# A change to a kernel

A Trainium2 kernel in Tile. Each change is traced through the code before it is run; then its result is given, and at the end why.

## The inputs

From the reference program:

~~~python
D_MODEL = 1024
BATCH = 1
SEQ = 2048
DEPTH = 1
N_META = 16
GRID_W = 64
Q_BLOCK = 128
ROPE_THETA = 10000.0
MLA_HEADS = 4
Q_LORA = 256
KV_LORA = 128
NOPE_DIM = 128
ROPE_DIM = 64
V_DIM = 128
QK_DIM = NOPE_DIM + ROPE_DIM
GQA_HEADS = 4
GQA_KV_HEADS = 2
GQA_DIM = 128
AXIAL_HALF = GQA_DIM // 2
MLA_WIDTH = MLA_HEADS * V_DIM
GQA_WIDTH = GQA_HEADS * GQA_DIM
MIX_WIDTH = MLA_WIDTH + GQA_WIDTH
IN_SPLITS = (Q_LORA, KV_LORA, ROPE_DIM, GQA_HEADS * GQA_DIM, GQA_KV_HEADS * GQA_DIM, GQA_KV_HEADS * GQA_DIM)
IN_COLS = sum(IN_SPLITS)
IN_OFFSETS = tuple(int(o) for o in np.cumsum(IN_SPLITS)[:-1])
N_EXPERTS = 32
TOP_K = 4
D_FF = D_MODEL
SWIGLU_LIMIT = 7.0
SWIGLU_ALPHA = 1.702
RMS_EPS = 1e-6
LN_EPS = 1e-5
DEEPNORM_ALPHA = (2.0 * DEPTH) ** 0.25
DEEPNORM_BETA = (8.0 * DEPTH) ** -0.25
kernel_name = 'hymba_mla_axialgqa_moe_deepnorm_encoder'
_drawn_inputs = setup_inputs
def setup_inputs(seed: int = 0) -> dict:
    key = jax.random.key(seed)
    ks = jax.random.split(key, 28)
    f32 = jnp.float32
    def nrm(k, shape, scale):
        return jax.random.normal(k, shape, f32) * scale
    def gain(k, shape):
        return 1.0 + 0.05 * jax.random.normal(k, shape, f32)
    Dp = DEPTH
    return {
        'x': jax.random.normal(ks[0], (BATCH, SEQ, D_MODEL), f32),
        'meta_tokens': nrm(ks[1], (N_META, D_MODEL), 1.0),
        'ln_emb_g': gain(ks[2], (D_MODEL,)),
        'ln_emb_b': nrm(ks[3], (D_MODEL,), 0.02),
        'w_in': nrm(ks[4], (Dp, D_MODEL, IN_COLS), D_MODEL ** -0.5),
        'g_q_a': gain(ks[5], (Dp, Q_LORA)),
        'w_q_b': nrm(ks[6], (Dp, Q_LORA, MLA_HEADS * QK_DIM), Q_LORA ** -0.5),
        'g_kv_a': gain(ks[7], (Dp, KV_LORA)),
        'w_kv_b': nrm(ks[8], (Dp, KV_LORA, MLA_HEADS * (NOPE_DIM + V_DIM)), KV_LORA ** -0.5),
        'g_q_gqa': gain(ks[9], (Dp, GQA_DIM)),
        'g_k_gqa': gain(ks[10], (Dp, GQA_DIM)),
        'g_o_mla': gain(ks[11], (Dp, MLA_WIDTH)),
        'g_o_gqa': gain(ks[12], (Dp, GQA_WIDTH)),
        'w_o': nrm(ks[13], (Dp, MIX_WIDTH, D_MODEL), DEEPNORM_BETA * MIX_WIDTH ** -0.5),
        'ln1_g': gain(ks[14], (Dp, D_MODEL)),
        'ln1_b': nrm(ks[15], (Dp, D_MODEL), 0.02),
        'w_router': nrm(ks[16], (Dp, D_MODEL, N_EXPERTS), D_MODEL ** -0.5),
        'b_router': nrm(ks[17], (Dp, N_EXPERTS), 0.01),
        'w_gate_up': nrm(ks[18], (Dp, N_EXPERTS, D_MODEL, 2 * D_FF), D_MODEL ** -0.5),
        'b_gate_up': nrm(ks[19], (Dp, N_EXPERTS, 2 * D_FF), 0.02),
        'w_down': nrm(ks[20], (Dp, N_EXPERTS, D_FF, D_MODEL), DEEPNORM_BETA * D_FF ** -0.5),
        'b_down': nrm(ks[21], (Dp, N_EXPERTS, D_MODEL), 0.02),
        'ln2_g': gain(ks[22], (Dp, D_MODEL)),
        'ln2_b': nrm(ks[23], (Dp, D_MODEL), 0.02),
    }
def setup_inputs(seed=0):
    import zlib
    import numpy as np
    out = dict(_drawn_inputs(seed))
    spreads = {}
    factors = {'b_router': 3.597, 'b_gate_up': 8.0, 'b_down': 6.418, 'ln2_b': 2.913}
    for name, (base, spread) in spreads.items():
        noise = np.random.default_rng([zlib.crc32(name.encode()), seed]).standard_normal(out[name].shape)
        drawn = base * np.exp(spread * noise) if base else spread * noise
        out[name] = __import__('jax').numpy.asarray(drawn.astype(out[name].dtype))
    for name, factor in factors.items():
        out[name] = (out[name] * factor).astype(out[name].dtype)
    return out
~~~

## The kernel

This version passes the check below. Parts that the changes do not touch are left out, as marked.

~~~python
import math
from contextlib import ExitStack
from functools import partial
from itertools import cycle
import numpy as np
import concourse.bass as bass
import concourse.tile as tile
from concourse import mybir
from concourse.bass import ds
from concourse.masks import make_identity
from concourse._compat import with_exitstack
F32 = mybir.dt.float32
F32R = mybir.dt.float32r
BF16 = mybir.dt.bfloat16
I32 = mybir.dt.int32
U32 = mybir.dt.uint32
AF = mybir.ActivationFunctionType
OP = mybir.AluOpType
AX = mybir.AxisListType
DRAM = bass.MemoryType.DRAM
PSUM = bass.MemoryType.PSUM
D = 1024
S = 2048
NM = 16
L = S + NM
NB = S // 128
H = 4
ROPE = 64
COLS = 1472
NE = 32
ALPHA = 2.0 ** 0.25
RMS_EPS = 1e-6
LN_EPS = 1e-5
# ... lines 34 to 37 left out
MLA_SCALE = 192.0 ** -0.5
GQA_SCALE = 128.0 ** -0.5
SAFE = 60.0
TS = S + 128
OB = 256
# ... lines 43 to 48 stand in the diff
    def cs(pos, dim):
        e = (-np.arange(0, dim, 2, dtype=np.float32) / np.float32(dim)).astype(np.float64)
        inv = np.power(10000.0, e).astype(np.float32)
        a = (pos.astype(np.float32)[:, None] * inv[None, :]).astype(np.float64)
        return np.cos(a).astype(np.float32), np.sin(a).astype(np.float32)
    pos = np.concatenate([np.arange(NM, L), np.arange(NM)])
    row = np.concatenate([np.repeat(np.arange(S // 64), 64), np.full(NM, -1)])
    col = np.concatenate([np.tile(np.arange(64), S // 64), np.arange(NM)])
    c1, s1 = cs(pos, 64)
    cr, sr = cs(row, 64)
    cc, sc = cs(col, 64)
    return np.ascontiguousarray(np.concatenate(
        [c1, c1, -s1, s1, cr, cr, cc, cc, -sr, sr, -sc, sc], axis=1))
class K:
    pass
def bcast(ap, n, parts=128):
    return bass.AP(tensor=ap.tensor, offset=ap.offset, ap=[[0, parts], [1, n]])
def col_view(ap, c):
    return bass.AP(tensor=ap.tensor, offset=ap.offset, ap=[[1, 128], [128, c]])
def setup(k, tc, ctx):
    nc = tc.nc
    k.tc, k.nc = tc, nc
    k.const = ctx.enter_context(tc.tile_pool(name="const", bufs=1))
    k.dram = ctx.enter_context(tc.tile_pool(name="dram", bufs=1, space=DRAM))
# ... lines 73 to 76 left out
    k.h_d = d("h_d", [S, D])
# ... lines 78 to 87 left out
    k.ones = k.const.tile([128, 128], F32, name="ones")
    nc.vector.memset(k.ones, 1.0)
    k.h1_d = d("h1_d", [S + 128, D])
    k.acc_d = d("acc_d", [S + 128, D])
    k.tbl_d = [d(f"tbl{i}", [NE * TS, 2]) for i in range(4)]
    k.ms = k.const.tile([128, NB // 4, 2, 4], F32, name="ms")
    k.flag = k.const.tile([1, 1], I32, name="flag")
    k.gshift = k.const.tile([128, 1], F32, name="gshift")
def split(k, hi, lo, src):
    k.nc.scalar.copy(hi, src)
    k.nc.vector.tensor_sub(lo, src, hi)
def rsqrt(k, *args):
    for _ in rsqrt_steps(k, *args):
        pass
def rsqrt_steps(k, pool, r, v, n, eps, name):
    nc = k.nc
    P, m = r.shape
    t = pool.tile([128, 2, 8], F32, name=name)
    w, y = t[:P, 0, :m], t[:P, 1, :m]
    nc.vector.tensor_scalar(w, v, 1.0 / n, eps, op0=OP.mult, op1=OP.add)
    nc.scalar.activation(y, w, AF.Sqrt)
    yield
    nc.vector.reciprocal(r, y)
    nc.vector.tensor_mul(w, w, r)
    nc.vector.tensor_mul(w, w, r)
    nc.vector.tensor_scalar(w, w, -0.5, 1.5, op0=OP.mult, op1=OP.add)
    nc.vector.tensor_mul(r, r, w)
def ln_stats(k, pool, src, P, name):
    nc = k.nc
    st = pool.tile([128, 2, 6], F32, name=name + "st")
    for i in range(2):
        nc.vector.bn_stats(st[:P, i], src[:P, i * 512:(i + 1) * 512])
    mv = pool.tile([128, 4], F32, name=name + "mv")
    nc.vector.bn_aggr(mv[:P, 0:2], st[:P].rearrange("p a b -> p (a b)"))
    rsqrt(k, pool, mv[:P, 2:3], mv[:P, 1:2], 1, LN_EPS, name + "rs")
    nc.vector.scalar_tensor_tensor(mv[:P, 3:4], mv[:P, 0:1], -1.0, mv[:P, 2:3], op0=OP.mult, op1=OP.mult)
    return mv
# ... lines 125 to 129 left out
def phase1(k, a):
    tc, nc = k.tc, k.nc
    with ExitStack() as ctx:
        wp = ctx.enter_context(tc.tile_pool(name="p1w", bufs=1))
        sb = ctx.enter_context(tc.tile_pool(name="p1s", bufs=2))
        ps = ctx.enter_context(tc.tile_pool(name="p1p", bufs=2, space=PSUM))
        lng = wp.tile([128, D], F32, name="lng")
        lnb = wp.tile([128, D], F32, name="lnb")
# ... lines 138 to 146 left out
        spare = cycle([("gh", [128, 3, 256], F32R, 2), ("gl", [128, 3, 256], F32R, 2), ("ev", [128, 2, 256], F32, 2),
                       ("sqt", [128, 2, 256], F32R, 2), ("rt", [128, 6, 128], F32, 1), ("rtt", [128, 6, 128], F32, 1)])
        wraw = {}
        def raw(n):
            name, shape, dtype, bufs = next(spare)
# ... lines 152 to 163 left out
        def load_b():
            qb = []
            for t in range(2):
                qb.append(sb.tile([128, 3, 256], F32R, name=("gh", "gl")[t]).rearrange("p a b -> p (a b)").bitcast(F32))
                nc.sync.dma_start(qb[t], a.w_q_b[0, t * 128:(t + 1) * 128, :])
            kv = []
            for t in range(2):
                kv.append(sb.tile([128, 2, 256], (F32, F32R)[t], name=("ev", "sqt")[t]).rearrange("p a b -> p (a b)").bitcast(F32))
# ... lines 172 to 197 left out
        def norm(B_):
            P, x = B_.P, B_.x
            mv = ln_stats(k, sb, x, P, "l0")
# ... lines 201 to 212 left out
                pt = ps.tile([128, 4, 128], F32, name="tr")
# ... lines 214 to 217 left out
        def z(B_, c):
# ... lines 219 to 221 left out
            pz = ps.tile([128, 512], F32, name="z", bufs=4)
# ... lines 223 to 228 left out
        def rot(B_, dst, src, mla, nh):
# ... lines 230 to 236 left out
            mv, m2v = [t[:P, :nh * w].rearrange("p (h w) -> p h w", w=w) for t in (m, m2)]
# ... lines 238 to 247 left out
        def low(B_):
            P, st = B_.P, sb.tile([128, 8], F32, name="st")
            B_.st = st
            pz = z(B_, 0)
# ... lines 252 to 268 left out
            pt = ps.tile([128, 4, 128], F32, name="tr")
# ... lines 270 to 278 left out
        def gqa_q(B_):
            P, st = B_.P, B_.st
# ... lines 281 to 283 left out
            pz = z(B_, 1)
# ... lines 285 to 290 left out
        def gqa_kv(B_):
            P, st, t0 = B_.P, B_.st, B_.t0
            pz = z(B_, 2)
# ... lines 294 to 305 left out
        def gqa_t(B_):
            P, t0 = B_.P, B_.t0
# ... lines 308 to 311 left out
                pt = ps.tile([128, 4, 128], F32, name="tr")
# ... lines 313 to 320 left out
        def val(B_, G):
            P, off, t0 = B_.P, B_.off, B_.t0
# ... lines 323 to 340 left out
        def qr_t(B_):
            P, t0 = B_.P, B_.t0
            pt = ps.tile([128, 4, 128], F32, name="tr")
# ... lines 344 to 349 left out
        def pair(G, t0, meta):
            n = G.n
            m = 1 if meta else 2
            def norms(h, sqt):
                pn = ps.tile([128, 512], F32, name="z", bufs=4)
                pv = pn.rearrange("p (a n) -> p a n", a=2)[:, :m, :n]
                nc.tensor.matmul(pv[:16], ones_r, sqt[:, :m, :n], start=True, stop=True)
                c = (t0 // 256) * H + h
                nc.vector.tensor_reduce(nn[:, :m, c:c + 1].rearrange("p a c -> p (a c)"), pv[:1], axis=AX.X, op=OP.max)
            last = None
            for h in range(H):
# ... lines 361 to 378 left out
                last = h, sqt
# ... lines 380 to 408 left out
        first = {0: z(blocks[0], 0)}
# ... lines 410 to 418 left out
        G = None
        rest = lambda: None
        for b in range(NB + 1):
            B_ = blocks[b]
            if b % 2 == 0:
                G = K()
# ... lines 425 to 431 left out
            rest = lambda: None
# ... lines 433 to 447 left out
            if b % 2 or B_.meta:
                rest = pair(G, (b - b % 2) * 128, B_.meta)
        gqa_t(B_)
        rest()
        rm = sb.tile([128, 2], F32, name="st")
        nc.vector.tensor_reduce(rm, rn, axis=AX.X, op=OP.max)
        pt = ps.tile([128, 4, 128], F32, name="tr")
# ... lines 455 to 464 left out
        gm = sb.tile([128, 8], F32, name="st")
# ... lines 466 to 470 left out
KC = [(i * 128, 128) for i in range(NB)] + [(S, MP)]
def row_max(k, sb, ps, buf):
    tc, nc = k.tc, k.nc
    flag = nc.values_load(k.flag[0:1, 0:1], min_val=0, max_val=1)
    with tc.If(flag != 0):
        for h in range(H):
            part = {}
            for i, (nm, src, n) in enumerate((("k", k.kn_d[h], L), ("q", k.qn_d[h], S), ("kr", k.kr_d, L),
                                              ("qr", k.qr_d[h], S))):
                rows = 64 if "r" in nm else 128
# ... lines 481 to 506 left out
def attention(k, a, pre):
    tc, nc = k.tc, k.nc
    with ExitStack() as ctx:
        ld = ctx.enter_context(tc.tile_pool(name="ald", bufs=2))
        sb = ctx.enter_context(tc.tile_pool(name="asb", bufs=2))
        kv = ctx.enter_context(tc.tile_pool(name="akv", bufs=1))
        rp = ctx.enter_context(tc.tile_pool(name="arp", bufs=1))
        ps = ctx.enter_context(tc.tile_pool(name="aps", bufs=2, space=PSUM))
# ... lines 515 to 588 left out
        def scores(u, i):
            st = ps.tile([128, 2, 512], F32, name="s")
            cs = KC[2 * i:2 * i + 2]
# ... lines 592 to 600 left out
            pf = sb.tile([128, 2, 512], F32, name="pf", bufs=3)
# ... lines 602 to 642 left out
        def finish(u):
# ... lines 644 to 666 left out
            row = (u.h if u.mla else H + u.h) * 128
            cs = slice(u.c * 512, u.c * 512 + 512)
# ... lines 669 to 689 left out
        for n, u in enumerate(units):
            key = (u.mla, u.h if u.mla else u.h // 2)
            if key not in heads:
# ... lines 693 to 698 left out
                else:
                    first = load_q(u) + ks[:2] + vs[:1]
# ... lines 701 to 715 left out
        late = {}
        go = rp.tile([128, 2 * H], F32, name="go")
        warm = ld.tile([1, 1], F32, name="warm")
        with tc.manual_schedule():
            first = [f() for f in first]
# ... lines 721 to 727 left out
        parts, done, end = {}, [], iter(())
# ... lines 729 to 750 left out
def big(pool, i, dtype=F32):
    t = pool.tile([128, BIG], F32R, name=f"big{i % 4}")
    return t if dtype == F32R else t.bitcast(dtype)
class Ahead:
    def __init__(self, k, a, pool):
        self.pool = pool
        self.k, self.a, self.raw, self.w = k, a, {}, []
        self.ssq = pool.tile([128, 512], F32, name="ssq")
# ... lines 759 to 784 left out
def project(k, a, pre):
# ... lines 786 to 794 left out
    k.r.spare = k.big.tile([128, 1], F32, name="spare")
    k.r.bias = k.const.tile([128, 16, NE], F32, name="biasT")
# ... lines 797 to 800 left out
    with ExitStack() as ctx:
        wp = ctx.enter_context(tc.tile_pool(name="ow", bufs=1))
        sb = ctx.enter_context(tc.tile_pool(name="os", bufs=2))
        ps = ctx.enter_context(tc.tile_pool(name="op", bufs=2, space=PSUM))
# ... lines 805 to 815 left out
        rs = wp.tile([128, NB // 4 * 8], F32, name="urs")
# ... lines 817 to 848 left out
        before = wp.tile([128, 128], BF16, name="before")
        nc.vector.tensor_scalar(before, diff, 0.0, None, op0=OP.is_gt)
# ... lines 851 to 854 left out
        ln = {}
        for n, src in (("g", a.ln1_g), ("b", a.ln1_b)):
            ln[n] = pre.pool.tile([128, D], F32, name="wor", bufs=2)
# ... lines 858 to 862 left out
        bdr = sb.tile([128, D], F32, name="at")
# ... lines 864 to 867 left out
            zero = sb.tile([128, D], F32, name="at")
# ... lines 869 to 876 left out
        class P:
            def rows(self, t):
# ... lines 879 to 890 left out
        def add(x, g):
            t, n, grp = g // 4, g // 2 % 2, g % 2
            ns = slice(n * 512, n * 512 + 512)
            if g == 0:
                x.r = sb.tile([128, 2, D], F32, name="r", bufs=3)
                x.st = sb.tile([128, 2, 2, 6], F32, name="l1st")
                x.mv = sb.tile([128, 2, 4], F32, name="l1mv")
# ... lines 898 to 905 left out
        def norm(x):
            root = rsqrt_steps(k, sb, x.mv[:, :x.nt, 2], x.mv[:, :x.nt, 1], 1, LN_EPS / ALPHA ** 2, "l1rs")
# ... lines 908 to 912 left out
            for t in range(x.nt):
                for ns in (slice(0, 512), slice(512, D)) if x.nt == 1 else (slice(0, D),):
                    nc.scalar.activation(x.r[:, t, ns], x.r[:, t, ns], AF.Identity, bias=x.mv[:, t, 3:4],
                                         scale=x.mv[:, t, 2:3])
# ... lines 917 to 926 left out
                pt = ps.tile([128, 4, 128], F32, name="tr")
# ... lines 928 to 993 left out
            pg = ps.tile([128, 4, 128], F32, name="tr")
# ... lines 995 to 998 left out
        def base(x, t, queue=nc.sync):
            at = sb.tile([128, D], F32, name="at")
# ... lines 1001 to 1006 left out
        def order(x):
# ... lines 1008 to 1027 left out
        groups = [(i, 2) for i in range(0, NB - 2, 2)] + [(NB - 2, 1), (NB - 1, 1)]
        xs = []
        u, raw = u0, pre.load_u(1)
        z = None
        for p, (t0, nt) in enumerate(groups):
# ... lines 1033 to 1040 left out
            last = norm(y) if y else iter(())
# ... lines 1042 to 1046 left out
            else:
                add(y, 4 * y.nt - 1)
            next(last, None)
            if t0 and t0 % 4 == 0:
                rms(t0 // 4)
# ... lines 1052 to 1054 left out
            next(last, None)
            if more:
                nu[2](1)
                u, h = nu, pre.load_h(sb, t0 // 2 + 1, "ht")
                if t0 + 4 < NB:
                    raw = pre.load_u(t0 // 2 + 2)
            next(last, None)
            if z:
                base(z, 0)
            if p == 0:
                add(x, 0)
                add(x, 2)
                mix(x, 3)
            mix(x, 1)
            if p:
                add(x, 0)
            add(x, 1)
            next(last, None)
# ... lines 1073 to 1085 left out
            if p:
                add(x, 2)
            if nt > 1:
                add(x, 3)
# ... lines 1090 to 1092 left out
            if nt > 1:
                mix(x, 5)
                add(x, 4)
# ... lines 1096 to 1099 left out
            if nt > 1:
                mix(x, 6)
                add(x, 5)
# ... lines 1103 to 1107 left out
            if nt > 1:
                mix(x, 7)
                add(x, 6)
            z = y
        rest = norm(y)
        mix(x, 0)
        add(y, 3)
        next(rest)
        mix(x, 1)
        for _ in rest:
            pass
        add(x, 0)
        add(x, 1)
        base(z, 0)
        base(z, 1)
        with tc.manual_schedule():
            rest = norm(x)
            mix(x, 2)
            turn(y, 0)
            add(x, 2)
            mix(x, 3)
            logits(y, 0)
            add(x, 3)
            next(rest)
            next(rest)
            choose(y)
            place(y)
            for _ in rest:
# ... lines 1136 to 1145 left out
            enter(x)
            k.r.bgu = big(k.big, 3)[:NE, :2 * D]
            nc.sync.dma_start(k.r.bgu, a.b_gate_up[0])
            base(y, 0)
            order(x)
# ... lines 1151 to 1163 stand in the diff
        def biases():
            pbias = ps.tile([128, 512], F32, name="g")
            bv = k.r.bgu.rearrange("e (m c t) -> e m t c", m=8, t=2)
            for m in range(8):
# ... lines 1168 to 1170 left out
            yield
            nc.scalar.copy(k.r.bias.rearrange("p m r -> p (m r)"), pbias)
        def leftover():
# ... lines 1174 to 1176 left out
            nc.vector.tensor_reduce(cc[:, 2:3], e, axis=AX.X, op=OP.add)
            nc.vector.tensor_sub(cc[:, 3:4], k.r.n, cc[:, 2:3])
            jr = wp.tile([NE, S // OB], F32, name="jr")
            nc.vector.tensor_scalar(jr, irow[:, :S // OB], float(OB), cc[:, 3:4], op0=OP.mult, op1=OP.is_lt)
            nc.vector.tensor_reduce(cc[:, 4:5], jr, axis=AX.X, op=OP.add)
            yield
            po = ps.tile([128, 512], F32, name="l")
            nc.tensor.matmul(po[:NE, 0:1], upper, cc[:, 4:5], start=True, stop=True)
            nc.tensor.matmul(po[:1, 64:65], k.ones[:NE, 0:1], cc[:, 4:5], start=True, stop=True)
# ... lines 1186 to 1188 left out
            nc.vector.scalar_tensor_tensor(cc[:, 7:8], ecol, float(TS), cc[:, 2:3], op0=OP.mult, op1=OP.add)
            nc.vector.scalar_tensor_tensor(cc[:, 0:1], cc[:, 5:6], -float(OB), cc[:, 7:8], op0=OP.mult, op1=OP.add)
# ... lines 1191 to 1195 left out
            yield
# ... lines 1197 to 1200 left out
            nc.vector.scalar_tensor_tensor(k.r.io, irow[:1], float(OB), po[:1, 256:256 + MAXI], op0=OP.mult, op1=OP.add)
        def biases_more():
            bv = k.r.bias.rearrange("c (m t) r -> c m t r", t=2)
            nc.vector.tensor_scalar_mul(biasa, bv[:, :, 0], SW_ALPHA)
            nc.vector.tensor_scalar_add(bv[:, :, 1], bv[:, :, 1], 1.0)
        def rows_of_biases():
            raws = []
            for c in range(2):
                raws.append(sb.tile([128, D], F32, name=f"y{c}", bufs=1))
                for i in range(2):
                    nc.sync.dma_start(raws[c][i * 32:i * 32 + 32], a.b_gate_up[0, :, c * D:c * D + D])
            nc.sync.dma_start(r2[0:32], k.r.R)
            nc.sync.dma_start(r2[32:64], k.r.R)
# ... lines 1214 to 1220 stand in the diff
            w, o = (a.w_gate_up, c * 256) if c < 8 else (a.w_down, (c - 8) * 256)
            src = w[0, ds(j.e, 1), :, o:o + 256]
            nc.sync.dma_start(raw, src.rearrange("o (t p) n -> p (o t) n", p=128))
            return raw
        def parts(j, c, raw):
            hi = sb.tile([128, 8, 256], F32R, name="whi", bufs=AHEAD_HI + 1)
            h = hi
            if c < 8 and j.mode != "ts":
                h = hi.rearrange("p t (two c) -> p t two c", two=2)
                raw = raw.rearrange("p t (c two) -> p t two c", two=2)
            nc.scalar.copy(h, raw)
            yield
            lo = sb.tile([128, 8, 256], F32R, name="wlo", bufs=AHEAD_LO + 1)
            l = lo
            if c < 8 and j.mode != "ts":
                l = lo.rearrange("p t (two c) -> p t two c", two=2)
            nc.vector.tensor_sub(l, raw, h)
            yield hi, lo
        def start(j):
            nb = (j.n + 127) // 128
            j.sl = k.big.tile([128, 4, 4, 2], F32, name="sl", bufs=3)
            for i in range(4):
                nc.sync.dma_start(j.sl[:, i, :nb], k.tbl_d[i][ds(j.off, nb * 128), :].rearrange("(j p) c -> p j c", p=128))
            j.tb = [(i * 128, min(128, j.n - i * 128)) for i in range(nb)]
        def index(j):
            j.idx = k.big.tile([128, 4], I32, name="idx", bufs=3)
            nb = len(j.tb)
            s2 = k.big.tile([128, 2, 4, 2], F32, name="sl2", bufs=2)
            nc.vector.tensor_add(s2[:, :, :nb], j.sl[:, 0:2, :nb], j.sl[:, 2:4, :nb])
# ... lines 1250 to 1256 stand in the diff
                nc.scalar.copy(j.sel, r2[:, j.r:j.r + 1].to_broadcast([64, 128]))
        def rows(j, i, xg=None):
            n = j.tb[i][1]
            if xg is None:
                xg = sb.tile([128, D], F32, name="xg")
            nc.gpsimd.indirect_dma_start(out=xg[:n], out_offset=None, in_=k.h1_d,
                                         in_offset=bass.IndirectOffsetOnAxis(ap=j.idx[:n, i:i + 1], axis=0))
            return xg
        def turns(j):
            n_ = j.n
            def one(i, g):
                if i == 0 and g == 0:
                    j.x = sb.tile([128, 8, 1024], F32R, name="x", bufs=1)
                if g == 0:
                    j.xg = j.early.pop(0) if j.early else rows(j, i)
                t0, n = j.tb[i]
                pt = ps.tile([128, 4, 128], F32, name="tr")
                for q in range(4):
                    c = g * 4 + q
                    nc.tensor.transpose(pt[:, q, :n], j.xg[:n, c * 128:(c + 1) * 128], k.ident[:n, :n])
                gs = slice(g * 4, g * 4 + 4)
                split(k, j.x[:, gs, t0:t0 + n], j.x[:, gs, n_ + t0:n_ + t0 + n], pt[:, :, :n])
            return [lambda i=i, g=g: one(i, g) for i in range(len(j.tb)) for g in range(2)]
        def gated(s, g, l, src):
            nc.vector.tensor_scalar(l, l, 1.0 + LIMIT, 1.0 - LIMIT, op0=OP.min, op1=OP.max)
            if isinstance(src, tuple):
                nc.vector.scalar_tensor_tensor(g, src[0], src[1], s, op0=OP.add, op1=OP.mult)
            else:
                nc.vector.tensor_mul(g, src, s)
            nc.vector.scalar_tensor_tensor(g, g, GATE_MAX, l, op0=OP.min, op1=OP.mult)
        def temps(n, w):
            return [sb.tile([128, 512], F32, name=x)[:n, :w] for x in ("ga", "li", "si")]
# ... lines 1289 to 1295 stand in the diff
            for i in range(8):
                nc.tensor.matmul(pz, j.x[:, i, :n], w[1][:, i], start=False, stop=i == 7)
            def after():
                g, l, s = temps(n, 128)
                nc.scalar.activation(s, pz[:, 0::2], AF.Sigmoid, scale=SW_ALPHA)
                nc.scalar.activation(l, pz[:, 1::2], AF.Identity, bias=k.ones[:n, 0:1])
                gated(s, g, l, pz[:, 0::2])
                yield
                pt = ps.tile([128, 4, 128], F32, name="tr")
                nc.tensor.transpose(pt[:, 0, :n], g, k.ident[:n, :n])
                yield
                nc.scalar.copy(j.ah[:, c, :n], pt[:, 0, :n])
                yield
                nc.vector.tensor_sub(j.al[:, c, :n], pt[:, 0, :n], j.ah[:, c, :n])
                yield
            return after()
        def up_ws(j, f, w):
            n = j.n
            o = []
            for t in range(2):
                pz = ps.tile([128, 512], F32, name="gl"[t])
                cs = slice(t * 128, t * 128 + 128)
                for i in range(8):
                    wh = w[0][:, i, cs]
                    if j.mode == "w3":
                        nc.tensor.matmul(pz[:, :n], wh, j.x[:, i, :n], start=i == 0, stop=False)
                        nc.tensor.matmul(pz[:, :n], wh, j.x[:, i, n:2 * n], start=False, stop=False)
                    else:
                        nc.tensor.matmul(pz[:, :2 * n], wh, j.x[:, i, :2 * n], start=i == 0, stop=False)
                for i in range(8):
                    nc.tensor.matmul(pz[:, :n], w[1][:, i, cs], j.x[:, i, :n], start=False, stop=i == 7)
                o.append(pz)
            bg, bl, ba = j.bias[:, 2 * f:2 * f + 1], j.bias[:, 2 * f + 1:2 * f + 2], j.biasa[:, f:f + 1]
            def after():
                g, l, s = temps(128, n)
                if j.mode == "w3":
                    nc.scalar.activation(s, o[0][:, :n], AF.Sigmoid, scale=SW_ALPHA, bias=ba)
                    nc.scalar.activation(l, o[1][:, :n], AF.Identity, bias=bl)
                    yield
                    gated(s, g, l, (o[0][:, :n], bg))
                else:
                    nc.scalar.activation(g, o[0][:, n:2 * n], AF.Identity, bias=bg)
                    nc.scalar.activation(l, o[1][:, n:2 * n], AF.Identity, bias=bl)
                    nc.vector.tensor_add(g, g, o[0][:, :n])
                    nc.scalar.activation(s, g, AF.Sigmoid, scale=SW_ALPHA)
                    yield
                    nc.vector.tensor_add(l, l, o[1][:, :n])
                    gated(s, g, l, g)
                yield
                nc.scalar.copy(j.ah[:, f, :n], g)
                yield
                nc.vector.tensor_sub(j.al[:, f, :n], g, j.ah[:, f, :n])
                yield
            return after()
        PASSES = [(p, 0, f) for f in range(7) for p in range(2)] + [(0, 1, f) for f in range(7)]
        PASSES += [(0, 0, 7), (1, 0, 7), (0, 1, 7)]
        def rows_out(j, i):
            n = j.tb[i][1]
# ... lines 1354 to 1359 stand in the diff
            def seg(o0, o1):
                for o in range(o0, o1):
# ... lines 1362 to 1370 stand in the diff
            n = j.n
            py = ps.tile([128, 512], F32, name="dn")[:, :n]
            def seg(o0, o1):
                for o in range(o0, o1):
                    p, q, f = PASSES[o]
                    nc.tensor.matmul(py, w[q][:, f, m * 128:m * 128 + 128], (j.ah, j.al)[p][:, f, :n],
                                     start=o == 0, stop=o == 23)
            def after():
                yt = sb.tile([128, 512], F32, name="ga")
                nc.scalar.copy(yt[:, :n], py)
                yield
                pt = ps.tile([128, 4, 128], F32, name="tr")
                for i, (t0, nt) in enumerate(j.tb):
                    nc.tensor.transpose(pt[:nt, i], yt[:, t0:t0 + nt], k.ident)
                yield
                cs = slice(c * 256 + m * 128, c * 256 + m * 128 + 128)
                for i, (t0, nt) in enumerate(j.tb):
                    nc.scalar.activation(j.y[i][:nt, cs], pt[:nt, i], AF.Copy, scale=j.gate[:nt, i, 1:2])
                    if c == 3 and m == 1:
# ... lines 1390 to 1396 stand in the diff
                r = order[len(jobs)]
# ... lines 1398 to 1404 stand in the diff
                start(j)
                jobs.append(j)
            return jobs[p]
        stream = [(p, c) for p in range(NE) for c in range(12)]
        raws, opened, got = [], [], []
        def fetch(n):
            while len(raws) < min(n, len(stream)):
                p, c = stream[len(raws)]
                raws.append(load(job(p), c))
        def high():
            i = len(opened)
            if i < len(stream) and i - len(got) <= AHEAD_HI - AHEAD_LO:
                fetch(i + 1)
                p, c = stream[i]
                opened.append(parts(job(p), c, raws[i]))
                next(opened[i])
        def low():
            i = len(got)
            if i < len(stream):
                if i == len(opened):
                    high()
                got.append(next(opened[i]))
# ... lines 1427 to 1430 left out
        class Line:
            after = late = None
            def step(self, seg, cuts, after, unit, fill, flush):
                if seg:
                    seg(0, cuts[0])
                finish(self.late)
                prev, self.after, self.late = self.after, after, None
                if flush:
                    finish(prev)
                next(prev or iter(()), None)
                if unit:
                    low()
                next(prev or iter(()), None)
                if unit:
                    high()
                next(prev or iter(()), None)
                self.late = prev
# ... lines 1448 to 1451 left out
        def run(line, j, get, after_j, units, extra={}):
            j.ah = sb.tile([128, 8, 512], F32R, name="ah", bufs=1)
            j.al = sb.tile([128, 8, 512], F32R, name="al", bufs=1)
            for f in range(8):
# ... lines 1456 to 1468 stand in the diff
                w = get(8 + c)
                for i in range(per):
                    seg, after = (down_ws if j.dw else down_ts)(j, c, i, w)
                    take = -(-len(nxt) // (4 * per - done))
# ... lines 1473 to 1478 stand in the diff
            fetch(1)
            index(j)
            for i in range(len(j.tb)):
                if i % 2 == 0:
                    t = big(k.big, 1 + i // 2)
                j.early.append(rows(j, i, t[:, i % 2 * D:i % 2 * D + D]))
            bias = biases()
            next(bias)
            rest = leftover()
            next(rest)
            first = turns(j)
            high()
            finish(bias)
            for t in first:
# ... lines 1493 to 1495 left out
            biases_more()
            low()
            for i in range(2, AHEAD_HI):
                high()
# ... lines 1500 to 1514 stand in the diff
            ov = j.bias.rearrange("c (m t) -> c m t", t=2)
            nc.sync.dma_start(ov, a.b_gate_up[0, ds(j.e, 1), :].rearrange("o (m c t) -> c (o m) t", m=8, t=2))
            j.biasa = sb.tile([128, 8], F32, name="obiasa")
            nc.vector.tensor_scalar_mul(j.biasa, ov[:, :, 0], SW_ALPHA)
# ... lines 1519 to 1523 left out
            line = Line()
            def piece(c):
                steps = parts(j, c, load(j, c))
                next(steps)
                return next(steps)
# ... lines 1529 to 1580 stand in the diff
    setup(k, tc, ctx)
    phase1(k, a)
    with tc.tile_pool(name="big", bufs=1) as k.big:
        with tc.tile_pool(name="pre", bufs=1) as pool:
# ... lines 1585 to 1592 stand in the diff
_OUT = ((1, S, D), 'float32')
def kernel(**inputs):
    import concourse.bacc as _bacc
    from concourse.bass_utils import run_bass_kernel_spmd as _run
    nc = _bacc.Bacc("TRN2", target_bir_lowering=False, num_devices=1)
# ... lines 1598 to 1609 left out
~~~

## The check

Each version is built for the chip and then run in the instruction-level simulator with its race detector on. The run must end, and the outputs must be finite and agree with the reference within bounds. A version can fail by a data race, a semaphore race, a deadlock, NaN or inf, wrong values, a read of memory that it has not written, or a refusal by the build. The simulator fills memory that was never written with NaN and refuses most reads of bytes that still belong to an earlier tile. Tile gives a tile its slot at its first write; tiles of one tag take their slots in the order in which the code first writes them, while other ready work may be reordered; a deadlock over slots is found when the kernel is built.

## Change 1, to the kernel above

~~~diff
--- before.py
+++ after.py
@@ -43,6 +43,7 @@
 CAPS = [512, 476, 444, 424, 376, 348, 332, 316, 316, 312, 312, 304, 300, 300, 292, 284,
         264, 244, 244, 232, 216, 212, 208, 200, 200, 188, 160, 128, 128, 128, 128, 128]
 MAXI = 8192 // OB + NE
+TICKS = [1, 2, 2, 2, 2, 2, 2, 0] + [0, 1, 1, 0, 1, 1, 0, 1, 1, 1] + [0] * 6
 def thin(n):
     return 256 < n <= 332 or 384 < n < 440
 def tables():
@@ -1151,13 +1152,13 @@
             gates(x)
             turn_g(x)
             base(x, 0, nc.scalar)
-def experts(k, a):
+def experts(k, a, out):
     tc, nc = k.tc, k.nc
     with ExitStack() as ctx:
         wp = ctx.enter_context(tc.tile_pool(name="ew", bufs=1))
         sb = ctx.enter_context(tc.tile_pool(name="es", bufs=2))
         ps = ctx.enter_context(tc.tile_pool(name="ep", bufs=2, space=PSUM))
-        bst = wp.tile([64, 2 * D], F32R, name="bst")
+        bst = wp.tile([128, 2 * D], F32R, name="bst")
         r2 = wp.tile([64, NE], F32, name="r2")
         biasa = wp.tile([128, 8, NE], F32, name="biasa")
         ecol, irow, crow, upper, spare = k.r.ecol, k.r.irow, k.r.crow, k.r.upper, k.r.spare
@@ -1214,7 +1215,7 @@
             yield
             for c in range(2):
                 cs = slice(c * D, c * D + D)
-                nc.scalar.copy(bst[:, cs], raws[c][:64])
+                nc.scalar.copy(bst[:64, cs], raws[c][:64])
                 nc.vector.tensor_sub(bst[32:64, cs], raws[c][32:64], bst[32:64, cs])
         def load(j, c):
             raw = big(k.big, c)[:, :2048].rearrange("p (t n) -> p t n", t=8)
@@ -1250,7 +1251,17 @@
             j.gate = k.big.tile([128, 4, 2], F32, name="gate", bufs=3)
             nc.vector.tensor_add(j.gate[:, :nb], s2[:, 0, :nb], s2[:, 1, :nb])
             free = k.big.tile([128, 4], F32, name="free", bufs=2)
-            nc.vector.tensor_scalar(free[:, :nb], j.gate[:, :nb, 0], 0.0, spare[:, 0:1], op0=OP.is_equal, op1=OP.mult)
+            row = spare[:, 0:1]
+            if j.last:
+                pf = ps.tile([128, 4, 128], F32, name="tr")
+                nc.tensor.matmul(pf[:, 0, 0:2], k.ones[0:1, :], j.gate[0:1, 0], start=True, stop=True)
+                f = k.big.tile([128, 2], F32, name="first")
+                nc.vector.tensor_scalar_max(f[:, 0:1], pf[:, 0, 0:1], 1.0)
+                nc.vector.tensor_copy(f[:, 1:2], pf[:, 0, 1:2])
+                row = f[:, 0:1]
+                nc.vector.tensor_scalar(free[:, :nb], j.gate[:, :nb, 0], 0.0, f[:, 1:2], op0=OP.is_equal, op1=OP.mult)
+                nc.vector.tensor_add(j.gate[:, :nb, 1], j.gate[:, :nb, 1], free[:, :nb])
+            nc.vector.tensor_scalar(free[:, :nb], j.gate[:, :nb, 0], 0.0, row, op0=OP.is_equal, op1=OP.mult)
             nc.vector.scalar_tensor_tensor(j.idx[:, :nb], j.gate[:, :nb, 0], -1.0, free[:, :nb], op0=OP.add, op1=OP.add)
             if j.mode == "ts":
                 j.sel = sb.tile([64, 128], F32R, name="sel")
@@ -1289,7 +1300,7 @@
         def up_ts(j, c, w):
             n = j.n
             pz = ps.tile([128, 512], F32, name="g")[:n, :256]
-            nc.tensor.matmul(pz, j.sel[:, :n], bst[:, c * 256:c * 256 + 256], start=True, stop=False)
+            nc.tensor.matmul(pz, j.sel[:, :n], bst[:64, c * 256:c * 256 + 256], start=True, stop=False)
             for i in range(8):
                 for o in (0, n):
                     nc.tensor.matmul(pz, j.x[:, i, o:o + n], w[0][:, i], start=False, stop=False)
@@ -1354,6 +1365,77 @@
             nc.gpsimd.indirect_dma_start(
                 out=k.acc_d, out_offset=bass.IndirectOffsetOnAxis(ap=j.idx[:n, i:i + 1], axis=0),
                 in_=j.y[i][:n], in_offset=None, compute_op=OP.add)
+        def ln_consts():
+            t = wp.tile([128, 2 * D], F32R, name="bst").bitcast(F32)
+            nc.sync.dma_start(t[:, :D], bcast(a.ln2_g, D))
+            nc.sync.dma_start(t[:, D:], bcast(a.ln2_b, D))
+            k.r.ln = t[:, :D], t[:, D:]
+        class Rows:
+            def __init__(self, x, name="l2"):
+                self.x = x
+                self.st = sb.tile([128, 4, 6], F32, name=name + "st", bufs=4)
+                self.mv = sb.tile([128, 4], F32, name=name + "mv", bufs=4)
+            def stats(self, i, n):
+                w = D // n
+                nc.vector.bn_stats(self.st[:, i], self.x[:, i * w:i * w + w])
+            def root(self, n):
+                nc.vector.bn_aggr(self.mv[:, 0:2], self.st[:, :n].rearrange("p a b -> p (a b)"))
+                self.rs = rsqrt_steps(k, sb, self.mv[:, 2:3], self.mv[:, 1:2], 1, LN_EPS, "l2rs")
+                next(self.rs)
+            def scale(self, to):
+                next(self.rs, None)
+                mv = self.mv
+                nc.vector.scalar_tensor_tensor(mv[:, 3:4], mv[:, 0:1], -1.0, mv[:, 2:3], op0=OP.mult, op1=OP.mult)
+                for h in HALVES:
+                    nc.scalar.activation(to[:, h], self.x[:, h], AF.Identity, bias=mv[:, 3:4], scale=mv[:, 2:3])
+            def shift(self, to):
+                g, b = k.r.ln
+                for h, e in zip(HALVES, (nc.vector, nc.gpsimd)):
+                    nc.vector.tensor_mul(to[:, h], to[:, h], g[:, h])
+                    e.tensor_add(to[:, h], to[:, h], b[:, h])
+        HALVES = slice(0, 512), slice(512, D)
+        def norms():
+            held = {}
+            for t in range(NB + 3):
+                if t < NB:
+                    name = ("xg", "y0", "xg", "y1", "y2", "y3")[t % 6]
+                    held[t] = Rows(sb.tile([128, D], F32, name=name, bufs=2 if name == "xg" else 1))
+                    nc.sync.dma_start(held[t].x, k.acc_d[t * 128:t * 128 + 128, :])
+                if 0 <= t - 1 < NB:
+                    x = held[t - 1]
+                    for i in range(2):
+                        x.stats(i, 2)
+                    x.root(2)
+                if 0 <= t - 2 < NB:
+                    x = held[t - 2]
+                    x.scale(x.x)
+                    x.shift(x.x)
+                if 0 <= t - 3 < NB:
+                    x = held.pop(t - 3)
+                    nc.sync.dma_start(out[0, (t - 3) * 128:(t - 2) * 128, :], x.x)
+                yield
+        def sums(j):
+            j.z = []
+            for i, (t0, n) in enumerate(j.tb):
+                if i % 2 == 0:
+                    t = big(k.big, i // 2)
+                x = Rows(t[:, i % 2 * D:i % 2 * D + D], "lz")
+                nc.gpsimd.indirect_dma_start(out=x.x, out_offset=None, in_=k.acc_d,
+                                             in_offset=bass.IndirectOffsetOnAxis(ap=j.idx[:, i:i + 1], axis=0))
+                j.z.append(x)
+        def rows_end(j, i, c, py):
+            x = j.z[i]
+            cs = slice(c * 256, c * 256 + 256)
+            nc.vector.scalar_tensor_tensor(x.x[:, cs], py, j.gate[:, i, 1:2], x.x[:, cs], op0=OP.mult, op1=OP.add)
+            x.stats(c, 4)
+            if c == 3:
+                x.root(4)
+                at = bass.IndirectOffsetOnAxis(ap=j.idx[:, i:i + 1], axis=0)
+                nc.gpsimd.indirect_dma_start(out=k.acc_d, out_offset=at, in_=x.x, in_offset=None)
+                y = sb.tile([128, D], F32, name=f"y{i}", bufs=1)
+                x.scale(y)
+                x.shift(y)
+                nc.gpsimd.indirect_dma_start(out=out[0], out_offset=at, in_=y, in_offset=None)
         def down_ts(j, c, i, w):
             t0, n = j.tb[i]
             py = ps.tile([128, 512], F32, name="dn")[:n, :256]
@@ -1362,9 +1444,12 @@
                     p, q, f = PASSES[o]
                     nc.tensor.matmul(py, (j.ah, j.al)[p][:, f, t0:t0 + n], w[q][:, f], start=o == 0, stop=o == 23)
             def after():
-                nc.scalar.activation(j.y[i][:n, c * 256:c * 256 + 256], py, AF.Copy, scale=j.gate[:n, i, 1:2])
-                if c == 3:
-                    rows_out(j, i)
+                if j.last:
+                    rows_end(j, i, c, py)
+                else:
+                    nc.scalar.activation(j.y[i][:n, c * 256:c * 256 + 256], py, AF.Copy, scale=j.gate[:n, i, 1:2])
+                    if c == 3:
+                        rows_out(j, i)
                 yield
             return seg, after()
         def down_ws(j, c, m, w):
@@ -1390,7 +1475,7 @@
                         rows_out(j, i)
                 yield
             return seg, after()
-        order = [i for p in zip(range(16), range(NE - 2, 14, -1)) for i in p][:NE - 1] + [NE - 1]
+        order = [i for p in zip(range(1, 16), range(NE - 1, 16, -1)) for i in p] + [16, 0]
         jobs = []
         def job(p):
             while len(jobs) <= p:
@@ -1398,7 +1483,7 @@
                 j = K()
                 j.r, j.n = r, CAPS[r]
                 j.mode = "ts" if j.n <= 128 else "w2" if j.n <= 248 else "w3"
-                j.dw = thin(j.n)
+                j.dw, j.last = thin(j.n), len(jobs) == NE - 1
                 j.e = nc.sync.value_load(k.r.eid[0:1, r:r + 1], min_val=0, max_val=NE - 1)
                 j.off = nc.sync.value_load(k.r.off[0:1, r:r + 1], min_val=0, max_val=(NE - 1) * TS)
                 j.bias, j.biasa, j.early = k.r.bias[:, :, r], biasa[:, :, r], []
@@ -1456,13 +1541,16 @@
                 w = get(f)
                 after = (up_ts if j.mode == "ts" else up_ws)(j, f, w)
                 line.step(None, [], after, units, [], False)
-                if f in extra:
-                    next(extra[f], None)
+                for g in extra.get(f, ()):
+                    next(g, None)
                 if f == 5 and after_j:
                     index(after_j)
             nb = len(j.tb)
             nxt = turns(after_j) if after_j else []
-            j.y = [sb.tile([128, D], F32, name=f"y{i}", bufs=1) for i in range(nb)]
+            if j.last:
+                sums(j)
+            else:
+                j.y = [sb.tile([128, D], F32, name=f"y{i}", bufs=1) for i in range(nb)]
             per = 2 if j.dw else nb
             done = 0
             for c in range(4):
@@ -1473,6 +1561,8 @@
                     first = done == 0
                     line.step(seg, [12, 21, 24] if first else [24], after, units and i == 0, nxt[:take], first)
                     nxt = nxt[take:]
+                    for g in extra.get(8 + done, ()):
+                        next(g, None)
                     done += 1
         with tc.manual_schedule():
             j = job(0)
@@ -1500,15 +1590,21 @@
             late = rows_of_biases()
             line = Line()
             for p in range(NE):
+                extra = {}
+                if p == 0:
+                    extra = {1: [late], 2: [rest], 3: [rest], 4: [late]}
+                elif p == NE - 1:
+                    ln_consts()
+                    ln = norms()
+                    extra = {f: [ln] * n for f, n in enumerate(TICKS)}
                 j = job(p)
-                run(line, j, lambda c: got[p * 12 + c], job(p + 1) if p + 1 < NE else None, True,
-                    {} if p else {1: late, 2: rest, 3: rest, 4: late})
+                run(line, j, lambda c: got[p * 12 + c], job(p + 1) if p + 1 < NE else None, True, extra)
             finish(line.late)
             finish(line.after)
         ni = nc.values_load(k.r.ni[0:1, 0:1], min_val=0, max_val=MAXI)
         with tc.For_i(0, ni) as it:
             j = K()
-            j.n, j.mode, j.dw, j.early = OB, "w3", False, []
+            j.n, j.mode, j.dw, j.last, j.early = OB, "w3", False, False, []
             j.e = nc.sync.value_load(k.r.ie[0:1, ds(it, 1)], min_val=0, max_val=NE - 1)
             j.off = nc.sync.value_load(k.r.io[0:1, ds(it, 1)], min_val=0, max_val=NE * TS - OB)
             j.bias = sb.tile([128, 16], F32, name="obias")
@@ -1529,52 +1625,18 @@
             run(line, j, piece, None, False)
             finish(line.late)
             finish(line.after)
-def last_norm(k, a, out):
-    tc, nc = k.tc, k.nc
-    with ExitStack() as ctx:
-        wp = ctx.enter_context(tc.tile_pool(name="fw", bufs=1))
-        sb = ctx.enter_context(tc.tile_pool(name="fs", bufs=2))
-        ctx.enter_context(tc.manual_schedule())
-        groups = [(0, 1), (1, 1)] + [(i, 2) for i in range(2, NB - 2, 2)] + [(NB - 2, 1), (NB - 1, 1)]
-        g = wp.tile([128, D], F32, name="ln2g")
-        b_ = wp.tile([128, D], F32, name="ln2b")
-        xs = []
-        for i, (b, n) in enumerate(groups):
-            x = wp.tile([128, n, D], F32, name=f"fx{i}")
-            rows = slice(b * 128, (b + n) * 128)
-            nc.sync.dma_start(x, k.acc_d[rows, :].rearrange("(t p) d -> p t d", p=128))
-            xs.append((x, n, rows))
-            if i == 0:
-                nc.scalar.dma_start(g, bcast(a.ln2_g, D))
-                nc.scalar.dma_start(b_, bcast(a.ln2_b, D))
-        def stats(x, n, rows):
-            st = sb.tile([128, 2, 2, 6], F32, name="l2st")
-            mv = sb.tile([128, 2, 4], F32, name="l2mv", bufs=3)
-            for t in range(n):
-                for i in range(2):
-                    nc.vector.bn_stats(st[:, t, i], x[:, t, i * 512:(i + 1) * 512])
-                nc.vector.bn_aggr(mv[:, t, 0:2], st[:, t].rearrange("p a b -> p (a b)"))
-            root = rsqrt_steps(k, sb, mv[:, :n, 2], mv[:, :n, 1], 1, LN_EPS, "l2rs")
-            next(root)
-            return mv, root
-        def scale(x, n, rows, mv, root):
-            next(root, None)
-            nc.vector.scalar_tensor_tensor(mv[:, :n, 3], mv[:, :n, 0], -1.0, mv[:, :n, 2], op0=OP.mult, op1=OP.mult)
-            for t in range(n):
-                nc.scalar.activation(x[:, t], x[:, t], AF.Identity, bias=mv[:, t, 3:4], scale=mv[:, t, 2:3])
-        def shift(x, n, rows):
-            for t in range(n):
-                nc.vector.tensor_mul(x[:, t], x[:, t], g)
-                nc.gpsimd.tensor_add(x[:, t], x[:, t], b_)
-            nc.sync.dma_start(out[0, rows, :].rearrange("(t p) d -> p t d", p=128), x)
-        held = {}
-        for i in range(len(xs) + 2):
-            if 1 <= i <= len(xs):
-                scale(*xs[i - 1], *held.pop(i - 1))
-            if i < len(xs):
-                held[i] = stats(*xs[i])
-            if i >= 2:
-                shift(*xs[i - 2])
+            row = k.big.tile([128, 4], I32, name="idx", bufs=3)
+            nc.vector.tensor_scalar(row[:, :len(j.tb)], j.gate[:, :len(j.tb), 0], -1.0, 0.0, op0=OP.add, op1=OP.max)
+            for i in range(len(j.tb)):
+                at = bass.IndirectOffsetOnAxis(ap=row[:, i:i + 1], axis=0)
+                x = Rows(sb.tile([128, D], F32, name="xg"))
+                nc.gpsimd.indirect_dma_start(out=x.x, out_offset=None, in_=k.acc_d, in_offset=at)
+                for h in range(2):
+                    x.stats(h, 2)
+                x.root(2)
+                x.scale(x.x)
+                x.shift(x.x)
+                nc.gpsimd.indirect_dma_start(out=out[0], out_offset=at, in_=x.x, in_offset=None)
 @with_exitstack
 def kernel_body(ctx: ExitStack, tc: tile.TileContext, a, out):
     k = K()
@@ -1585,8 +1647,7 @@
             pre = Ahead(k, a, pool)
             attention(k, a, pre)
             project(k, a, pre)
-        experts(k, a)
-    last_norm(k, a, out)
+        experts(k, a, out)
 _INS = ['x', 'meta_tokens', 'ln_emb_g', 'ln_emb_b', 'w_in', 'g_q_a', 'w_q_b', 'g_kv_a', 'w_kv_b', 'g_q_gqa',
         'g_k_gqa', 'g_o_mla', 'g_o_gqa', 'w_o', 'ln1_g', 'ln1_b', 'w_router', 'b_router', 'w_gate_up', 'b_gate_up',
         'w_down', 'b_down', 'ln2_g', 'ln2_b']
~~~

### Trace

**Step 1. Hunks in order.**
- `TICKS`: 24 counts that pace a generator.
- `experts` takes `out`; `bst` goes from 64 to 128 partitions, and its uses are cut to `[:64]`.
- `index`: for `j.last`, a PSUM tile of tag `tr`, a K=1 matmul, a tile `first`, and changed `j.gate` and `j.idx` for empty slots.
- New `ln_consts` (second tile of tag `bst`), `Rows`, `norms` (tags `xg`, `y0`..`y3`, tensors `acc_d` and `out`), `sums` (tags `big0`, `big1`), `rows_end`.
- `down_ts` branches on `j.last`. `order` now ends with 16, 0. `extra` holds lists.
- `run` calls `sums` for the last job and ticks `extra` in the down part.
- The overflow loop renormalizes its rows. `last_norm` is removed.

**Step 2. `order`.** `zip(range(1, 16), range(NE - 1, 16, -1))` gives 15 pairs: 1, 31, 2, 30, ... 15, 17. With `[16, 0]` that makes 32 distinct ranks. The first job is rank 1: n=476, four blocks, the last of 92 rows, and `rows` writes `xg[:n]` while `one` reads `[:n]`. The second is rank 31, mode "ts". Its `j.sel` reads `r2` in `index`, at f == 5 of p=0. `rows_of_biases` is advanced once before the loop, where `r2` is loaded, and at f=1 and f=4, before that. The dictionary keeps the former tick positions.

**Step 3. Second `bst`.** Do readers of the first tile survive into p=31? Readers are `up_ts` of ranks 27 to 31, which hold positions 1, 3, 5, 7 and 9. The last job is rank 0, n=512, "w3". So `ln_consts` writes after every reader has been issued, and Tile's release orders it. Both tiles have the same shape, and bytes per partition are unchanged because fewer partitions already reserve them all. All 128 rows are written by `bcast`.

**Step 4. `index` for rank 0.** It is called in p=30 at f == 5. `pf[:, 0, 0:2]` is [128,2]; lhsT is `k.ones[0:1, :]`, rhs `j.gate[0:1, 0]` is [1,2], K=1, one bank, legal fp32. `k.ones` is set in `setup`. Slot 0 yields (token+1, gate). An empty slot has gate 0 at column 0, so it gets gate += g0 and idx = 0 - 1 + (token0+1) = token0. With an empty expert, max(0, 1) gives idx 0 and weight 0. Real slots keep idx = token. The in-place add to column 1 follows the matmul by tracked dependencies, and column 0 is unchanged before the second comparison. Rank 16 is "w3" with `thin(264)` true, so `pf` is read by Vector and freed before the `tr` tiles of its down part.

**Step 5. Previous job's scatter against the first tick.** Could `norms` read `acc_d` before rank 16's `rows_out` is issued? At the end of p=30 the last `after` is in `line.after`. In the step of f=0 of p=31, `prev` gets three `next` calls: copy, transposes, then activations with `rows_out` at c == 3, m == 1. Only afterwards does `for g in extra.get(f, ())` run. So all scatters precede the first load of `acc_d` in program order, and the y0..y2 tiles have their last readers before tick t=1 asks for y0.

**Step 6. Ticks and slots.** The generator yields 19 times. f=0..6 give 1+2·6 = 13 ticks, t=0..12. Indices 9, 10, 12, 13, 15, 16 give t=13..18, and index 17 finds the end. First trip: t=0 loads xg, t=1 does its statistics, t=2 scales and shifts, t=3 stores. Middle: t=6 asks for a third xg when t=0 was stored at t=3; t=7 asks for y0, stored at t=4. Last: t=18 stores block 15. `l2rs` has two slots; `root(t-1)` is issued before `scale(t-2)`, so exactly two are alive, which fits. `l2st` and `l2mv` have four.

**Step 7. `rows_end` against `norms`.** Rank 0 has `thin(512)` false, so per=4 and done runs 0..15. c == 3 is done 12..15, index 20 and later, after the generator ended at 17. So y0..y3 have been stored in program order, and the plain writes to `out` precede the indirect ones. Are the two writes to `out` ordered? Tile tracks RAW, WAR and WAW through its access history, and both name `out`; whether an argument tensor is tracked like a pool tile is not printed. The y slots give partial order too: y{i}'s first write waits for stores from that slot.

**Step 8. `sums` and `big`.** The danger is a weight load into `big0` or `big1` issued after `sums`, which would wait for rank 0's end while rank 0 waits for the weights. Raw c=8 uses `big0`, c=9 `big1`, 10 and 11 `big2` and `big3`. Each step with `unit` makes one `low` and one `high`. After f=7, `got` is 8 plus the low lead and `opened` 8 plus the high lead. `for i in range(2, AHEAD_HI)` suggests a high lead of at least two, so c=9 is loaded by then. If c=9's subtraction is still pending, it comes in the step of done=0, on Vector, while the gather waits on GpSimd. The rows of `big1` are first read at c=0, i=2, later. TICKS 7 and 8 are zero, so no GpSimd shift blocks Vector meanwhile. The values of AHEAD_HI and AHEAD_LO are left out; no cycle appears in the printed lines.

**Step 9. Duplicated destinations.** The DMA page of the Trainium skill says that with a repeated index one writer's data lands. Here it is a plain write, not an add. An empty slot gathers the same `h1_d` and `acc_d` row, has the same gate and the same arithmetic, so every writer carries the same bytes. All `sums` gathers precede any `rows_end` scatter, so later blocks do not add twice. Whichever lands, the row is right.

**Step 10. `rows_end` operands.** `scalar_tensor_tensor` takes one PSUM input `py` and one SBUF input, within the PSUM page's limit of one. Four `bn_stats` of 256 fill `st[:, 0:4]`, and `bn_aggr` reads all. GpSimd's add touches SBUF only. Statistics are of the updated row; the normalized row goes to `y`, the raw sum back to `acc_d`.

**Step 11. Overflow loop.** `j.last` is set False, so pads go to spare rows as before. After `finish(line.after)`, `row` = max(gate-1, 0): pads recompute row 0 from the finished `acc_d`, again identical bytes. The gather follows the accumulation through `acc_d`, whose rows include rank 0's write. `k.r.ln` persists in `wp`. Later iterations renormalize any row they touch again.

**Step 12. Weighing.** Space grows by about 1 KiB of small tiles and the total cannot be formed. The values match the removed normalization: same epsilon, gain and bias. The riskiest new access is the gather of `sums` into `big0`/`big1`, closed by the lookahead of `high` and `low` in `step`; next is the double write of `out`, closed by program order and tracked dependencies. No certain fault was found, so the forecast is that this version passes.

Verdict before the run: it passes the check (chance of passing: 73 in 100).

### Result

The version passed the check.

## Why change 1 passed

A near version deadlocked:

~~~text
DeadlockException: Deadlock detected!
Tile l2st_43095 (needed by I-43177, InstBNStats from kernel.py::1380) is waiting for a slot of tag 'l2st' (without tag= or offset=, a tile's tag is its name) of pool 'es' (bufs=4); all of that tag's slots are held by l2st_42956, l2st_42961, l2st_42967, l2st_42972.
Tile dn_43242 (needed by I-43243, InstMatmult from kernel.py::1445) is waiting for a slot of tag 'dn' (without tag= or offset=, a tile's tag is its name) of pool 'ep' (bufs=2); all of that tag's slots are held by dn_43144, dn_43196.
If the tiles on a line above must be live at the same time, raise bufs= for their tag or give some of them another tag.
[cut]
~~~

From that version to this one:

~~~diff
--- before.py
+++ after.py
@@ -1372,8 +1372,8 @@
             k.r.ln = t[:, :D], t[:, D:]
         class Rows:
-            def __init__(self, x):
+            def __init__(self, x, name="l2"):
                 self.x = x
-                self.st = sb.tile([128, 4, 6], F32, name="l2st", bufs=4)
-                self.mv = sb.tile([128, 4], F32, name="l2mv", bufs=4)
+                self.st = sb.tile([128, 4, 6], F32, name=name + "st", bufs=4)
+                self.mv = sb.tile([128, 4], F32, name=name + "mv", bufs=4)
             def stats(self, i, n):
                 w = D // n
@@ -1420,5 +1420,5 @@
                 if i % 2 == 0:
                     t = big(k.big, i // 2)
-                x = Rows(t[:, i % 2 * D:i % 2 * D + D])
+                x = Rows(t[:, i % 2 * D:i % 2 * D + D], "lz")
                 nc.gpsimd.indirect_dma_start(out=x.x, out_offset=None, in_=k.acc_d,
                                              in_offset=bass.IndirectOffsetOnAxis(ap=j.idx[:, i:i + 1], axis=0))
~~~

The tight place is the statistics tiles of `Rows`. The last job's four rows get `st` written at c=0 (done 0 to 3) and keep it until `x.root(4)` at c=3 (done 12 to 15). Meanwhile `norms` still runs its ticks at indices 9, 10, 12, 13, 15 and 16. `Rows(..., "lz")` gives the four rows their own tag, so each side has its own `bufs=4`.

The near version had one tag, `l2st`. Its message shows a `bn_stats` waiting for a slot while `l2st_42956`, `_42961`, `_42967` and `_42972` hold all four. Their close numbering fits the four made in `sums`. By count the waiter is likely block 14's, at index 12: done 3's `after` has then run, so all four are written.

The Vector work that empties the `dn` banks is issued behind that instruction under `tc.manual_schedule()`. Hence `dn_43242` waits too, and `x.root(4)` at c=3, which would free the four tiles and is Vector work behind that instruction as well, never comes.

The deciding rule comes from the message: a tag's slots must cover every tile live at once. The `mv` tiles are first written at c=3, after the generator has ended, so `st` alone forces the new tag.

On a chip. No chip run of this version is shown, and a pass in the simulator leaves that open.

The trace in hindsight. The forecast was right. Step 6 came nearest: its tick count (13, then six more, end at index 17) holds on recount, as does "`l2st` and `l2mv` have four". But it counted only the rows of `norms`. No step sets the four `lz` tiles, live from done 0 to done 15, against the ticks that run among them, so the risk the near version met went unexamined. Step 7 had the needed numbers ("index 20 and later") and used them only for the y tiles and the writes to `out`. Step 2 is false in one place: the diff prints `late = rows_of_biases()`, `line = Line()` and the loop over `p` on consecutive lines, so the generator is not advanced before the loop. Its first advance, at f=1, loads `r2`, and its second, at f=4, writes `bst`; both still come before `index` at f == 5, so that step's conclusion stands. Step 8 rested on AHEAD_HI and AHEAD_LO, left out; the pass settles that no slot cycle exists there, and step 7's open question about the two writes to `out` as far as the race detector sees it.

To carry over. When a class that allocates tiles serves two interleaved users under manual scheduling, count per tag the tiles live from first write to last read, across both users, at each interleaving point.
